# A change to a kernel

A Trainium2 kernel in raw Bass. Each change is traced through the code before it is run; then its result is given, and at the end why.

## The inputs

From the reference program:

~~~python
D_MODEL = 1024
BATCH = 1
SEQ = 128
DEPTH = 1
DEC_BATCH = 1
DEC_SEQ = 1024
PAST_LEN = 128
GRID_W = 64
GLA_HEADS = 4
GLA_KEY = D_MODEL // 2
GLA_VAL = D_MODEL
GLA_DK = GLA_KEY // GLA_HEADS
GLA_DV = GLA_VAL // GLA_HEADS
GATE_RANK = 16
GLA_TAU = 16.0
GLA_CHUNK = 64
S5_WIDTH = D_MODEL
S5_GROUP = 16
S5_GROUPS = S5_WIDTH // S5_GROUP
S5_STATE = 64
S5_CHUNK = 128
LRU_WIDTH = 3 * D_MODEL // 2
LRU_BLOCK = 128
LRU_BLOCKS = LRU_WIDTH // LRU_BLOCK
LRU_CONV = 4
LRU_C = 8.0
MLP_HIDDEN = 4 * D_MODEL
ALPHA = (2.0 * DEPTH) ** 0.25
BETA = (8.0 * DEPTH) ** -0.25
IN_WIDTHS = (GLA_KEY, GLA_KEY, GLA_VAL, GLA_VAL, 2 * GATE_RANK, S5_WIDTH, LRU_WIDTH, LRU_WIDTH, 3 * D_MODEL)
IN_COLS = sum(IN_WIDTHS)
kernel_name = "hybrid_gla_s5_rglru_flow_step"
F32 = jnp.float32
~~~

The reference program's inputs, by name, type and shape:

~~~text
x_prompt: float32 [1, 128, 1024]
x_sample: float32 [1, 1024, 1024]
state_gla: float32 [1, 1, 2, 4, 128, 256]
state_s5_re: float32 [1, 1, 2, 64, 64]
state_s5_im: float32 [1, 1, 2, 64, 64]
state_lru: float32 [1, 1, 2, 1536]
c: float32 [1, 1024]
c_ctx: float32 [1024]
w_ada: float32 [1, 1024, 6144]
b_ada: float32 [1, 6144]
w_in: float32 [1, 1024, 10272]
gla_w_gate: float32 [1, 2, 16, 512]
gla_b_gate: float32 [1, 2, 512]
gla_norm_g: float32 [1, 1024]
s5_lam_re: float32 [1, 2, 64, 64]
s5_lam_im: float32 [1, 2, 64, 64]
s5_log_step: float32 [1, 2, 64]
s5_b_re: float32 [1, 64, 64, 16]
s5_b_im: float32 [1, 64, 64, 16]
s5_c_re: float32 [1, 64, 16, 64]
s5_c_im: float32 [1, 64, 16, 64]
s5_d: float32 [1, 1024]
s5_w_glu: float32 [1, 1024, 1024]
lru_conv_w: float32 [1, 4, 1536]
lru_conv_b: float32 [1, 1536]
lru_w_a: float32 [1, 2, 12, 128, 128]
lru_b_a: float32 [1, 2, 1536]
lru_w_i: float32 [1, 2, 12, 128, 128]
lru_b_i: float32 [1, 2, 1536]
lru_lam: float32 [1, 2, 1536]
w_br_gla: float32 [1, 1024, 1024]
w_br_s5: float32 [1, 1024, 1024]
w_br_lru: float32 [1, 1536, 1024]
w_out: float32 [1, 1024, 1024]
ln1_g: float32 [1, 1024]
ln1_b: float32 [1, 1024]
ln2_g: float32 [1, 1024]
ln2_b: float32 [1, 1024]
w_mlp_in: float32 [1, 1024, 4096]
w_mlp_out: float32 [1, 4096, 1024]
~~~

## The kernel

This version passes the check below. Parts that the changes do not touch are left out, as marked.

~~~python
from contextlib import ExitStack
import numpy as np
import concourse.bass as bass
from concourse import mybir
F32 = mybir.dt.float32
F32R = mybir.dt.float32r
I32 = mybir.dt.int32
ALU = mybir.AluOpType
ACT = mybir.ActivationFunctionType
P = 128
D = 1024
KD = D // P
TC = 128
TS = 1024
T = TC + TS
NB = 3
BW = T // NB
GRID_W = 64
ROWS = TS // GRID_W
ALPHA = 2.0 ** 0.25
# ... lines 21 to 23 left out
DV = 256
RANK = 16
GLA_TAU = 16.0
GCH = 64
NPAIR = T // P
LBLK = 12
CONV = 4
LRU_C = 8.0
NMOD1 = 2 * KD
NROW = KD - 1
LXW = T + 6
LXC = 2
LXS = TC + 5
# ... lines 37 to 48 left out
UW = 1024
# ... lines 50 to 53 left out
    def __init__(self, eng, sem, i=0, per=0):
        self.eng, self.sem, self.base, self.per, self.n = eng, sem, i * per, per, 0
    def mark(self, ins):
        ins.then_inc(self.sem, 1)
        self.n += 1
# ... lines 59 to 73 left out
class Core:
    def __init__(self, nc, ctx, dram):
        self.nc, self.ctx, self.dram = nc, ctx, dram
        self.zero = ctx.enter_context(nc.sbuf_tensor("zero", [P, 1], F32))[:, 0:1]
        self.psum = ctx.enter_context(nc.psum_tensor("bank", [P, 8 * 512], F32))
        self.bank = [self.psum[:, i * 512:(i + 1) * 512] for i in range(8)]
        self.stage, self.sems = 1, []
    def sem(self, name):
        self.sems.append(self.nc.alloc_semaphore(name=f"stage{self.stage}_{name}"))
        return self.sems[-1]
# ... lines 84 to 88 left out
    def __init__(self, core, ctx, name, raw_width=UW):
        nc = core.nc
        self.core = core
# ... lines 92 to 105 left out
    def load(self, sync, u, par, src, width=UW):
# ... lines 107 to 146 left out
def modulate_and_lru(core, hhi, hlo, mod):
    nc, dram = core.nc, core.dram
    with ExitStack() as ctx:
        ctx.callback(core.end_stage)
        def sb(name, shape, dt=F32):
            return ctx.enter_context(nc.sbuf_tensor(name, shape, dt))
        def sem(name):
            return core.sem(name)
        NSR, NSC = 4, 5
        S = Stream(core, ctx, "lru")
        lw_raw = sb("lw_raw", [P, 4 * P])
# ... lines 158 to 165 stand in the diff
        s2 = sb("lru_s2", [P, LBLK, 2])
        acc = sb("lru_acc", [P, LBLK, 2])
        tiny = sb("lru_tiny", [P, 1])
        warm = sb("lru_warm", [P, 1])
        with ExitStack() as early:
            def tmp_sb(name, shape):
                return early.enter_context(nc.sbuf_tensor(name, shape, F32))
            x = tmp_sb("x", [P, KD, T])
            pos_r = tmp_sb("pos_r", [P, KD // 2, ROWS])
            pos_c = tmp_sb("pos_c", [P, KD // 2, GRID_W])
            crow = tmp_sb("crow", [P, 2, D])
            prod = tmp_sb("prod", [P, D])
            dot = tmp_sb("dot", [P, NROW, 2])
            wrow = [tmp_sb(f"wrow{s}", [P, D]) for s in range(NSR)]
# ... lines 180 to 188 left out
        at = [sb(f"at{d}", [P, T]) for d in range(2)]
        ht = [sb(f"ht{d}", [P, T]) for d in range(2)]
# ... lines 191 to 203 stand in the diff
        wrow_in = [sem(f"wrow_in{s}") for s in range(NSR)]
        wcol_in = [sem(f"wcol_in{s}") for s in range(NSC)]
# ... lines 206 to 213 stand in the diff
                sync.sem_inc(S.split_done, 2)
                def load_x(i):
# ... lines 216 to 220 left out
                def load_gates(i):
                    if i < LBLK:
# ... lines 223 to 233 stand in the diff
                    sync.dma_start(wrow[m % NSR][:], dram["w_ada_rows"][m]).then_inc(wrow_in[m % NSR], 16)
                def load_col(m):
                    if m >= NSC:
                        sync.wait_ge(col_used, m - NSC + 1)
                    sync.dma_start(wcol[m % NSC][:], dram["w_ada"][m]).then_inc(wcol_in[m % NSC], 16)
                def load_pixels(k):
                    sync.dma_start(x[:, k, :], dram["x_t"][k]).then_inc(x_in[k], 16)
                def store_y(i):
                    sync.wait_ge(y_done, i + 1)
                    sync.dma_start(dram["y_lru"][i + 1], y[:]).then_inc(y_out, 16)
                sync.dma_start(csilu[:], dram["cvec"]).then_inc(cvec_in, 16)
                load_col(0)
                sync.dma_start(crow[:].rearrange("p c d -> p (c d)"),
                               dram["crow"].rearrange("c d -> (c d)").partition_broadcast(P)).then_inc(crow_in, 16)
                for m in range(3):
                    load_row(m)
# ... lines 250 to 256 stand in the diff
                    load_pixels(k)
                load_row(4)
                load_col(5)
                load_row(5)
                load_col(6)
                load_pixels(3)
                load_row(6)
# ... lines 264 to 267 left out
                    load_pixels(k)
                load_col(8)
# ... lines 270 to 288 stand in the diff
                sync.wait_ge(y_out, 16 * LBLK)
            @block.gpsimd
            def _(pool):
# ... lines 292 to 300 left out
                for i in range(LBLK):
# ... lines 302 to 304 left out
                        S.split_lo(pool, 2 * i + 4, 0)
                    if i + 1 < LBLK:
# ... lines 307 to 320 stand in the diff
                        w = slice(k * P, (k + 1) * P)
# ... lines 322 to 331 stand in the diff
                    if i == 0:
                        pe.wait_ge(lo_done, KD * (b + 1))
                    if n >= 2:
                        pe.wait_ge(x_free, n - 1)
                    band(2 * i, b, core.bank[n % 2][:, 0:BW]).then_inc(x_mm, 1)
                def y_band(i, b):
                    if i:
# ... lines 339 to 345 stand in the diff
                        pe.wait_ge(xl_done, i + 1)
                    for g in range(first, first + count):
# ... lines 348 to 350 left out
                        if n >= 3:
                            pe.wait_ge(g_free, n - 2)
# ... lines 353 to 355 left out
                        pe.matmul(out, lw_lo[:, w], xc_hi[:, cols], start=False, stop=True).then_inc(g_mm, 1)
# ... lines 357 to 375 left out
            def _(act):
# ... lines 377 to 387 left out
                def evac_x(i, b):
# ... lines 389 to 395 left out
                    else:
                        c0 = LXS + b * BW - TC
# ... lines 398 to 444 left out
                for n in range(NB * KD):
                    b, k = divmod(n, KD)
                    act.wait_ge(h_done, n + 1)
                    act.activation(hhi[:, k, b * BW:(b + 1) * BW], h[n % 4][:], ACT.Copy).then_inc(hi_done, 1)
# ... lines 449 to 462 left out
                for i in range(LBLK):
# ... lines 464 to 476 left out
                    roots(i)
# ... lines 478 to 489 stand in the diff
                def coefficients():
                    dve.wait_ge(z_done, 2)
                    lam = params[:, :, PC_C:PC_C + 2]
                    st(dve.tensor_scalar(s1[:], z[:], 2.0, None, ALU.add))
# ... lines 494 to 506 left out
                    dve.sem_inc(c_done, 1)
                def convolve(i):
                    x = xc[i % 2]
                    dve.wait_ge(x_free, NB * (i + 1))
# ... lines 511 to 517 left out
                    ins.then_inc(conv_done, 1)
                    dve.wait_ge(conv_done, i + 1)
                def low_part(i):
                    dve.wait_ge(xh_done, i + 1)
# ... lines 522 to 553 left out
                def modulation():
                    dve.wait_ge(silu_done, 2)
                    for m in range(NROW):
                        dve.wait_ge(wrow_in[m % NSR], 16 * (m // NSR + 1))
                        for c in range(2):
                            ins = dve.scalar_tensor_tensor(prod[:], wrow[m % NSR][:], 1.0, crow[:, c, :], ALU.mult, ALU.mult,
                                                           accum_out=dot[:, m, c:c + 1])
                            ins.then_inc(row_used, 1)
                            dve.wait_ge(row_used, 2 * m + c + 1)
                    dve.wait_ge(small_in, 48)
                    for k in range(KD):
                        dve.wait_ge(x_in[k], 16)
                        xs = x[:, k, TC:].rearrange("p (r c) -> p r c", c=GRID_W)
                        dve.tensor_tensor(xs, xs, grid_table(pos_r, pos_c, k), ALU.add).then_inc(pos_done, 1)
                    bias = bada[:, 0:NMOD1].unsqueeze(2).to_broadcast([P, NMOD1, 2])
                    dve.wait_ge(col_used, NCOL)
                    st.mark(dve.tensor_tensor(mod[:, 0:NROW, :], dot[:], bias[:, 0:NROW], ALU.add))
                    st(dve.tensor_tensor(mod[:, NROW:NMOD1, :], core.bank[7][:, 0:2 * NCOL].rearrange("p (m c) -> p m c", c=2),
                                         bias[:, NROW:NMOD1], ALU.add))
                    st(dve.tensor_scalar(mod[:, KD:2 * KD, :], mod[:, KD:2 * KD, :], 1.0, None, ALU.add))
                    dve.wait_ge(pos_done, KD)
                    for n in range(NB * KD + 1):
                        if n < NB * KD:
                            b, k = divmod(n, KD)
                            if n >= 4:
                                dve.wait_ge(lo_done, n - 3)
                            lo, hi = b * BW, (b + 1) * BW
                            parts = [(0, lo, TC), (1, TC, hi)] if b == 0 else [(1, lo, hi)]
                            for c, x0, x1 in parts:
                                ins = dve.tensor_scalar(h[n % 4][:, x0 - lo:x1 - lo], x[:, k, x0:x1], mod[:, KD + k, c:c + 1],
                                                        mod[:, k, c:c + 1], ALU.mult, ALU.add)
                            ins.then_inc(h_done, 1)
                        if n:
                            b, k = divmod(n - 1, KD)
                            cols = slice(b * BW, (b + 1) * BW)
                            dve.wait_ge(hi_done, n)
                            dve.tensor_tensor(hlo[:, k, cols], h[(n - 1) % 4][:], hhi[:, k, cols].bitcast(F32),
                                              ALU.subtract).then_inc(lo_done, 1)
# ... lines 592 to 594 left out
                dve.sem_inc(zero_done, 1)
# ... lines 596 to 599 left out
                for i in range(LBLK):
# ... lines 601 to 604 left out
                    squares(i)
                    if i + 1 < LBLK:
# ... lines 607 to 618 stand in the diff
        ctx.callback(core.end_stage)
        def sb(name, shape, dt=F32):
            return ctx.enter_context(nc.sbuf_tensor(name, shape, dt))
        def sem(name):
            return core.sem(name)
        S = Stream(core, ctx, "gla")
# ... lines 625 to 641 left out
        ones = sb("ones", [P, P])
# ... lines 643 to 647 left out
        eps = sb("gla_eps", [P, 1])
# ... lines 649 to 656 left out
        y_out = [sem(f"y_out{b}") for b in range(NB)]
# ... lines 658 to 720 left out
        ITEM, FREED = {}, []
# ... lines 722 to 756 left out
        with nc.Block() as block:
# ... lines 758 to 822 left out
            def _(pe):
                def band(n):
                    u, b = divmod(n, NB)
                    if b == 0:
                        pe.wait_ge(S.split_done, u + 3)
                    if n >= 2:
                        pe.wait_ge(band_free, n - 1)
                    out = core.bank[n % 2][:, 0:BW]
                    cols = slice(b * BW, (b + 1) * BW)
                    for kk in range(KD):
                        w = slice(kk * P, (kk + 1) * P)
                        for x, (wts, r) in enumerate(((S.hi, hhi), (S.hi, hlo), (S.lo, hhi))):
                            mm = pe.matmul(out, wts[u % 2][:, w], r[:, kk, cols],
                                           start=(kk == 0 and x == 0), stop=(kk == KD - 1 and x == 2))
                    mm.then_inc(band_mm, 1)
                def item(key):
                    kind, h, d, x = key
                    n = ITEM[key]
                    if n >= 2:
                        on_dve, count = FREED[n - 2]
# ... lines 843 to 853 left out
                    elif kind == "value":
                        group = VALUES[h][x]
                        pe.wait_ge(band_free, NB * UNITS.index(("v", h, 1)) + group[-1] // NB + 1)
                        for y, n0 in enumerate(group):
                            for w in range(2):
                                c0 = y * DV + w * P
# ... lines 860 to 890 left out
                def outputs(h, s):
# ... lines 892 to 897 left out
                    for w in range(2):
# ... lines 899 to 901 left out
                        for c in inter:
                            half = c if d == 0 else 1 - c
                            t0 = n * P + half * GCH
# ... lines 905 to 1065 left out
            def _(dve):
# ... lines 1067 to 1095 left out
                def collect(h, s):
# ... lines 1097 to 1101 left out
                    psum = out_psum(s).rearrange("p (v t) -> p v t", v=2)
# ... lines 1103 to 1255 left out
def s5_and_gates(core, hhi, hlo):
    nc, dram = core.nc, core.dram
    with ExitStack() as ctx:
        ctx.callback(core.end_stage)
        def sb(name, shape, dt=F32):
            return ctx.enter_context(nc.sbuf_tensor(name, shape, dt))
        def sem(name):
            return core.sem(name)
# ... lines 1264 to 1270 left out
        S = Stream(core, ctx, "s5")
# ... lines 1272 to 1283 left out
        with ExitStack() as early:
            def tmp_sb(name, shape):
                return early.enter_context(nc.sbuf_tensor(name, shape, F32))
# ... lines 1287 to 1330 left out
        tab_in, y_out = [tab_in0, tab_in1], [y_out0, y_out1]
# ... lines 1332 to 1348 left out
        count = 2
# ... lines 1350 to 1359 left out
        with nc.Block() as block:
# ... lines 1361 to 1505 left out
            def _(pe):
                def band(n):
                    u, b = divmod(n, NB)
                    par = u % 2
                    if b == 0:
                        pe.wait_ge(S.split_done, u + 3)
                    if n >= 2:
                        pe.wait_ge(band_free, n - 1)
                    out = core.bank[n % 2][:, 0:BW]
                    cols = slice(b * BW, (b + 1) * BW)
                    for k in range(KD):
                        w = slice(k * P, (k + 1) * P)
                        for x, (wts, r) in enumerate(((S.hi, hhi), (S.hi, hlo), (S.lo, hhi))):
                            mm = pe.matmul(out, wts[par][:, w], r[:, k, cols],
                                           start=(k == 0 and x == 0), stop=(k == KD - 1 and x == 2))
                    mm.then_inc(band_done, 1)
# ... lines 1522 to 1732 left out
            def _(dve):
# ... lines 1734 to 1893 left out
                def states(n):
# ... lines 1895 to 1903 left out
                    dve.sem_inc(w_free, 1)
# ... lines 1905 to 1914 left out
                    dve.sem_inc(scan_done, 1)
# ... lines 1916 to 1925 left out
                    st.sync()
                    dve.sem_inc(rot_done, 1)
# ... lines 1928 to 1934 stand in the diff
        def sb(name, shape, dt=F32):
            return ctx.enter_context(nc.sbuf_tensor(name, shape, dt))
        def sem(name):
            return core.sem(name)
        USED0 = 9
        GLU, LRU, GLA_, S5_, OUT = range(5)
# ... lines 1941 to 1945 left out
        S = Stream(core, ctx, "mrg")
        yhi = sb("yhi", [P, LBLK, T], F32R)
# ... lines 1948 to 1956 stand in the diff
        yin_in = [sem(f"yin_in{s}") for s in range(4)]
        y_out = [sem(f"y_out{s}") for s in range(2)]
        gt_in = [sem(f"gt_in{s}") for s in range(2)]
        sq = yin_mem[:, 0:KD * BW].rearrange("p (k t) -> p k t", k=KD)
# ... lines 1961 to 1971 stand in the diff
                             "cent_done", "sq_done", "qs_done", "var_mm", "rs_done", "xh_done", "t_done", "h_hi", "lo_done",
                             "xa_done", "ahi_done", "alo_done", "out_done", "sum_s", "y_stored"))
        sd_s, ln_made = sem("sd_s"), sem("ln_made")
        x_in = [sem(f"x_in{m}") for m in range(KD)]
        WHI = [S.hi[0][:], S.hi[1][:]] + [yhi[:, n, 0:UW] for n in (8, 9, 10, 11, 0, 1)]
        WLO = [S.lo[0][:], S.lo[1][:]] + [ylo[:, n, 0:UW] for n in (8, 9, 10, 11, 0, 1)]
# ... lines 1978 to 2028 left out
        def band_cols(b):
            return slice(b * BW, (b + 1) * BW)
# ... lines 2031 to 2033 left out
        for ph, name, off in ((LRU, "y_lru", 1), (GLA_, "y_gla", 2), (S5_, "y_s5", 0)):
# ... lines 2035 to 2048 left out
        def fill_act(act, n, src=None, slot=None, f=None):
# ... lines 2050 to 2062 left out
            act.activation(dst, src, ACT.Copy).then_inc(hi_f, 1)
        def fill_dve(dve, n, src=None, slot=None, f=None):
# ... lines 2065 to 2072 left out
        with nc.Block() as block:
            @block.sync
            def _(sync):
                S.prime(sync)
                sync.sem_inc(used, USED0)
# ... lines 2078 to 2087 stand in the diff
                def lru_units(m):
# ... lines 2089 to 2109 stand in the diff
                    sync.wait_ge(filled, FILL[OUT] + m + 1)
                    sync.dma_start(x1[:, m, :], dram["x_t"][m]).then_inc(x_in[m], 16)
# ... lines 2112 to 2127 left out
                for b in range(NB):
                    for half in range(2):
                        ks = slice(half * KD // 2, (half + 1) * KD // 2)
                        sync.wait_ge(out_done, KD * b + KD // 2 * (half + 1))
                        sync.dma_start(dram["y"].rearrange("k p t -> p k t")[:, ks, band_cols(b)],
                                       x1[:, ks, band_cols(b)]).then_inc(y_stored, 16)
# ... lines 2134 to 2140 stand in the diff
                with pool.Fori(0, 4) as i:
                    for j in range(2):
# ... lines 2143 to 2148 left out
                for ph in (GLA_, S5_):
                    with pool.Fori(0, 4) as i:
# ... lines 2151 to 2156 stand in the diff
                                       ALU.subtract).then_inc(S.split_done, 1)
            @block.tensor
            def _(pe):
                def tile_product(ph, i, j):
                    order = ORDER[ph]
                    pe.wait_ge(S.bank_free[j], 12 * ph + 3 * i + 3)
                    for k, slot in enumerate(order):
# ... lines 2164 to 2169 left out
                        pe.wait_ge(filled, FILL[ph] + k + 1)
# ... lines 2171 to 2183 left out
                def ready(n):
# ... lines 2185 to 2190 left out
                    else:
                        eng, count = FREED[n - 6]
                        pe.wait_ge(act_free if eng == "act" else dve_free, count)
# ... lines 2194 to 2207 left out
                def visit(n):
                    kind, i, x, b, u = VISITS[n]
                    ready(n)
                    if kind == "out":
                        if x == 0:
                            pe.wait_ge(alo_done, EVAC[i, HG - 1, b])
                        products(n, range(HG), 0, HG - 1, HG * (x % 2), yhi[:, KD:], ylo[:, KD:])
                    else:
# ... lines 2216 to 2225 stand in the diff
                ready(1)
                products(1, range(KD - 1), 0, KD - 1, 0, yhi, ylo)
                products(0, [KD - 1], 0, KD - 1, 0, yhi, ylo)
                products(1, [KD - 1], 0, KD - 1, 0, yhi, ylo)
# ... lines 2230 to 2252 left out
            def _(act):
                def issue_s5(k):
# ... lines 2255 to 2266 stand in the diff
                for m in range(KD):
                    if m < 2:
                        act.wait_ge(filled, KD)
                    else:
                        act.wait_ge(y_out[m % 2], 16 * (m // 2))
# ... lines 2272 to 2278 left out
                    act.dma_start(dram["y_s5"][m], gt[m % 2][:]).then_inc(y_out[m % 2], 16)
# ... lines 2280 to 2283 left out
                def unit_hi(u):
# ... lines 2285 to 2291 left out
                    act.activation(WHI[SLOT[u]], S.raw[u % 2], ACT.Copy).then_inc(S.hi_done, 1)
# ... lines 2293 to 2327 left out
                def rstd(q):
                    act.wait_ge(var_mm, q + 1)
                    if q:
                        act.wait_ge(xh_done, KD * q)
                    act.activation(sd, core.bank[7][:, 0:BW], ACT.Ln, bias=eps[:, 0:1]).then_inc(sd_s, 1)
                    act.wait_ge(sd_s, q + 1)
                    act.activation(sd, sd, ACT.Exp, scale=-0.5).then_inc(rs_done, 1)
                def high(b, ks):
                    for k in ks:
                        act.wait_ge(xh_done, KD * b + k + 1)
# ... lines 2338 to 2341 left out
                    for k in ks:
                        act.wait_ge(t_done, KD * b + k + 1)
                        act.activation(yhi[:, k, band_cols(b)], sq[:, k, :], ACT.Copy).then_inc(h_hi, 1)
                def residual(b, k):
                    act.wait_ge(t_done, KD * b + k + 1)
                    xk = x1[:, k, band_cols(b)]
                    act.activation(xk, xk, ACT.Identity, scale=ga[:, k:k + 1], bias=ba[:, k:k + 1]).then_inc(xa_done, 1)
                def final(b, k):
                    act.wait_ge(xh_done, KD * (NB + b) + k + 1)
                    xk = x1[:, k, band_cols(b)]
                    act.activation(xk, xk, ACT.Identity, scale=lnp[:, 2, k:k + 1], bias=lnp[:, 3, k:k + 1]).then_inc(out_done, 1)
                for m in range(KD):
# ... lines 2354 to 2356 left out
                    act.wait_ge(merged_done, m + 1)
                    if m >= 4:
# ... lines 2359 to 2368 stand in the diff
                    if b == 2 and x == 0:
                        high(0, (6, 7))
# ... lines 2371 to 2410 left out
            def _(dve):
# ... lines 2412 to 2415 left out
                for m in range(KD):
                    dve.wait_ge(S.bank_free[m % 2], 3 * (m // 2) + 6)
                    gm = gt[m % 2][:]
                    tmp = x1[:, m % 2, :]
                    st(dve.tensor_tensor(tmp, yhi[:, m, :].bitcast(F32), ylo[:, m, :].bitcast(F32), ALU.add))
                    dve.tensor_tensor(gm, gm, tmp, ALU.mult).then_inc(glu_done, 1)
                    dve.wait_ge(glu_done, m + 1)
                    if m < 4:
# ... lines 2424 to 2436 stand in the diff
                    dve.wait_ge(used, USED0 + USED[ph] + k * (m + 1))
                    dve.wait_ge(gt_in[par], 16 * (4 * (ph - 1) + m // 2 + 1))
                    for b in range(NB):
                        cols = slice(b * BW, (b + 1) * BW)
                        bk, dst, g = core.bank[3 * par + b][:, 0:BW], x1[:, m, cols], gt[par][:, cols]
                        if ph == LRU:
                            ins = dve.tensor_tensor(dst, bk, g, ALU.mult)
                            ins.then_inc(S.bank_free[par], 1)
                        else:
                            st(dve.tensor_tensor(g, bk, g, ALU.mult))
                            dve.tensor_tensor(dst, dst, g, ALU.add).then_inc(S.bank_free[par], 1)
                    dve.wait_ge(S.bank_free[par], 3 * (4 * ph + m // 2) + 6)
# ... lines 2449 to 2459 stand in the diff
                    gated(GLA_, m)
# ... lines 2461 to 2466 stand in the diff
                    if m == KD - 2:
# ... lines 2468 to 2473 stand in the diff
                    m = VISITS[n][2]
                    dve.wait_ge(x_in[m], 16)
                    xs = x1[:, m, TC:].rearrange("p (r c) -> p r c", c=GRID_W)
                    dve.tensor_tensor(xs, xs, grid_table(pos_r, pos_c, m), ALU.add).then_inc(pos_added, 1)
                def add_sum(m, b, first):
                    xs = xsum[:, band_cols(b)]
# ... lines 2480 to 2483 left out
                def combine(n):
# ... lines 2485 to 2489 left out
                    dve.scalar_tensor_tensor(xk, xk, ALPHA, mt[n % 2], ALU.mult, ALU.add).then_inc(mixed, 1)
                    dve.wait_ge(mixed, n + 1)
                    add_sum(m, b, n % KD == 0)
                    if n % KD == KD - 1:
                        dve.sem_inc(xs_done, 1)
                def centre(q, b):
                    dve.wait_ge(mean_mm, q + 1)
# ... lines 2497 to 2500 left out
                def spread(q):
                    dve.wait_ge(sq_done, 2 * q + 2)
                    if q:
                        dve.wait_ge(var_mm, q)
                    for half in (4, 2):
                        st(dve.tensor_tensor(sq[:, 0:half], sq[:, 0:half], sq[:, half:2 * half], ALU.add))
                    dve.tensor_tensor(qs, sq[:, 0], sq[:, 1], ALU.add).then_inc(qs_done, 1)
                def scaled(q, b, k):
                    if k == 0:
                        dve.wait_ge(rs_done, q + 1)
                    xk = x1[:, k, band_cols(b)]
                    dve.tensor_tensor(xk, xk, sd, ALU.mult).then_inc(xh_done, 1)
                def low(b, k):
                    dve.wait_ge(h_hi, KD * b + k + 1)
                    dve.tensor_tensor(ylo[:, k, band_cols(b)], sq[:, k, :], yhi[:, k, band_cols(b)].bitcast(F32),
                                      ALU.subtract).then_inc(lo_done, 1)
                def evac_in(n):
# ... lines 2518 to 2525 stand in the diff
                    kind, i, m, b, u = VISITS[n]
# ... lines 2527 to 2529 left out
                    for c, c0, c1 in parts(b):
                        ins = dve.scalar_tensor_tensor(x1[:, m, c0:c1], core.bank[n % 6][:, c0 - b * BW:c1 - b * BW],
                                                       mod[:, 5 * KD + m, c:c + 1], x1[:, m, c0:c1], ALU.mult, ALU.add)
                    ins.then_inc(dve_free, 1)
                    if i == NHG - 1:
                        dve.wait_ge(dve_free, FREED[n][1])
                        add_sum(m, b, m == 0)
                        if m == KD - 1:
                            dve.sem_inc(xs_done, 1)
# ... lines 2539 to 2593 left out
def build(nc, dram):
    with ExitStack() as ctx:
        core = Core(nc, ctx, dram)
        mod = ctx.enter_context(nc.sbuf_tensor("mod", [P, 6 * KD, 2], F32))
        with ExitStack() as hctx:
            hhi = hctx.enter_context(nc.sbuf_tensor("hhi", [P, KD, T], F32R))
            hlo = hctx.enter_context(nc.sbuf_tensor("hlo", [P, KD, T], F32R))
            modulate_and_lru(core, hhi, hlo, mod)
# ... lines 2602 to 2609 stand in the diff
def tables():
    quarter = D // 4
# ... lines 2612 to 2621 left out
def layout(a):
# ... lines 2623 to 2625 left out
    part = [w_in[:, cols[n]:cols[n + 1]] for n in range(9)]
    q, k, v, r, glr, u, lx, ly, gates = part
# ... lines 2628 to 2635 stand in the diff
    ulx, uly, ug = units(lx, slice(None)), units(ly, slice(None)), units(gates, slice(None))
    out["lru_units"] = np.stack([ulx, uly], axis=1).reshape(2 * LBLK, P, UW)
    wa, wi = f["lru_w_a"][0], f["lru_w_i"][0]
    out["lru_w"] = np.ascontiguousarray(np.stack([wa[0], wi[0], wa[1], wi[1]], axis=1).transpose(0, 2, 1, 3)).reshape(LBLK, P, 4 * P)
    def rows(m):
        return m.reshape(-1, LBLK, P)
# ... lines 2642 to 2672 left out
    st = np.stack([f["state_s5_re"][0, 0], f["state_s5_im"][0, 0]])
# ... lines 2674 to 2698 left out
    arrays, dram = {}, {}
    for name, a in layout(inputs).items():
        arrays[f"in_{name}"] = a
        dram[name] = nc.dram_tensor(f"in_{name}", a.shape, mybir.dt.from_np(a.dtype), kind="ExternalInput").ap()
    for name, shape in SCRATCH.items():
        dram[name] = nc.dram_tensor(f"mid_{name}", shape, F32, kind="Internal").ap()
    for name, shape in OUTPUTS.items():
        dram[name] = nc.dram_tensor(f"out_{name}", shape, F32, kind="ExternalOutput").ap()
# ... lines 2707 to 2713 left out
~~~

## The check

Each version is built for the chip and then run in the instruction-level simulator with its race detector on. The run must end, and the outputs must be finite and agree with the reference within bounds. A version can fail by a data race, a semaphore race, a deadlock, NaN or inf, wrong values, a read of memory that it has not written, or a refusal by the build. The simulator fills memory that was never written with NaN and refuses most reads of bytes that still belong to an earlier tile.

## Change 1, to the kernel above

~~~diff
--- before.py
+++ after.py
@@ -158,8 +158,7 @@
         lw_hi = sb("lw_hi", [P, 4 * P], F32R)
         lw_lo = sb("lw_lo", [P, 4 * P], F32R)
         params = sb("lru_params", [P, LBLK, NPC])
-        ada = [sb(f"ada{s}", [P, UW]) for s in range(NB)]
-        bada = sb("bada", [P, 6 * KD])
+        bada = sb("bada", [P, NMOD1])
         csilu = sb("csilu", [P, KD, 2])
         z = sb("lru_z", [P, LBLK, 2])
         s1 = sb("lru_s1", [P, LBLK, 2])
@@ -191,13 +190,12 @@
         y = sb("lru_y", [P, T])
         fin = sb("lru_fin", [P, 2, LBLK])
         (params_in, lw_in, lw_hi_done, lw_done, zero_done, z_done, c_done, dve_s, act_s, x_mm, x_free, y_mm,
-         y_free, g_mm, g_free, ada_used, conv_done, xh_done, xl_done, tanh_done, s_done, f_done, b_done, dir_done, y_done,
-         y_out, fin_out, mod_done) = (
+         y_free, g_mm, g_free, conv_done, xh_done, xl_done, tanh_done, s_done, f_done, b_done, dir_done, y_done,
+         y_out, fin_out) = (
             sem(n) for n in (
                 "params_in", "lw_in", "lw_hi_done", "lw_done", "zero_done", "z_done", "c_done", "dve_s", "act_s",
-                "x_mm", "x_free", "y_mm", "y_free", "g_mm", "g_free", "ada_used", "conv_done", "xh_done", "xl_done",
-                "tanh_done", "s_done", "f_done", "b_done", "dir_done", "y_done", "y_out", "fin_out", "mod_done"))
-        ada_in = [sem(f"ada_in{s}") for s in range(NB)]
+                "x_mm", "x_free", "y_mm", "y_free", "g_mm", "g_free", "conv_done", "xh_done", "xl_done",
+                "tanh_done", "s_done", "f_done", "b_done", "dir_done", "y_done", "y_out", "fin_out"))
         cvec_in, small_in, crow_in, silu_done, row_used, col_used, pos_done, h_done, hi_done, lo_done = (
             sem(n) for n in ("cvec_in", "small_in", "crow_in", "silu_done", "row_used", "col_used", "pos_done", "h_done", "hi_done",
                              "lo_done"))
@@ -206,8 +204,6 @@
         x_in = [sem(f"x_in{k}") for k in range(KD)]
         GN = 4 * NB
         NCOL = NMOD1 - NROW
-        NLATE = 6 * KD - NMOD1
-        LATE_BANK = (3, 4, 7)
         with nc.Block() as block:
             @block.sync
             def _(sync):
@@ -223,11 +219,6 @@
                         if i:
                             sync.wait_ge(lw_done, i)
                         sync.dma_start(lw_raw[:], dram["lru_w"][i]).then_inc(lw_in, 16)
-                def load_ada(i):
-                    for a in range(NB * i, min(NB * i + NB, NLATE)):
-                        if i:
-                            sync.wait_ge(ada_used, a - NB + 1)
-                        sync.dma_start(ada[a % NB][:], dram["w_ada"][NCOL + a]).then_inc(ada_in[a % NB], 16)
                 def load_row(m):
                     if m >= NSR:
                         sync.wait_ge(row_used, 2 * (m - NSR + 1))
@@ -250,7 +241,7 @@
                     load_col(m + 1)
                 load_row(3)
                 load_col(4)
-                sync.dma_start(bada[:], dram["bada"]).then_inc(small_in, 16)
+                sync.dma_start(bada[:], dram["bada"][:, 0:NMOD1]).then_inc(small_in, 16)
                 sync.dma_start(pos_r[:], dram["pos_r"]).then_inc(small_in, 16)
                 sync.dma_start(pos_c[:], dram["pos_c"]).then_inc(small_in, 16)
                 for k in range(3):
@@ -270,19 +261,16 @@
                 load_y(0)
                 sync.dma_start(params[:, :, 0:PC_NEG], dram["lru_params"]).then_inc(params_in, 16)
                 load_gates(0)
-                load_ada(0)
                 load_x(1)
                 load_y(1)
                 load_x(2)
                 load_gates(1)
-                load_ada(1)
                 for i in range(LBLK):
                     if i:
                         store_y(i - 1)
                     load_y(i + 2)
                     load_x(i + 3)
                     load_gates(i + 2)
-                    load_ada(i + 2)
                 store_y(LBLK - 1)
                 sync.dma_start(dram["new_lru"], fin[:]).then_inc(fin_out, 16)
                 sync.wait_ge(fin_out, 16)
@@ -307,14 +295,8 @@
                         gates_lo(i + 1)
             @block.tensor
             def _(pe):
-                def late(a):
-                    pe.wait_ge(ada_in[a % NB], 16 * (a // NB + 1))
-                    c0 = BW + 2 * (a // NB)
-                    return [(core.bank[LATE_BANK[a % NB]][:, c0:c0 + 2], ada[a % NB][:, k * P:(k + 1) * P], csilu[:, k, :]) for k in range(KD)]
-                def band(u, b, out, a=NLATE):
+                def band(u, b, out):
                     cols = slice(b * BW, (b + 1) * BW)
-                    if a < NLATE:
-                        part = late(a)
                     if b == 0:
                         pe.wait_ge(S.split_done, u + 3)
                     for k in range(KD):
@@ -322,10 +304,6 @@
                         for n, (wts, r) in enumerate(((S.hi, hhi), (S.hi, hlo), (S.lo, hhi))):
                             mm = pe.matmul(out, wts[u % 2][:, w], r[:, k, cols],
                                            start=(k == 0 and n == 0), stop=(k == KD - 1 and n == 2))
-                        if a < NLATE:
-                            ins = pe.matmul(part[k][0], part[k][1], part[k][2], start=(k == 0), stop=(k == KD - 1))
-                    if a < NLATE:
-                        ins.then_inc(ada_used, 1)
                     return mm
                 def x_band(i, b):
                     n = NB * i + b
@@ -339,7 +317,7 @@
                         pe.wait_ge(y_free, NB * (i - 1) + min(b + 2, NB))
                         if b == NB - 1:
                             pe.wait_ge(g_free, GN * i)
-                    band(2 * i + 1, b, core.bank[2 + b][:, 0:BW], NB * (i - 1) + b if i else NLATE).then_inc(y_mm, 1)
+                    band(2 * i + 1, b, core.bank[2 + b][:, 0:BW]).then_inc(y_mm, 1)
                 def gates(i, first, count):
                     if first == 0:
                         pe.wait_ge(lw_done, i + 1)
@@ -478,12 +456,6 @@
                     if i + 1 < LBLK:
                         evac_y(i + 1)
                         act.activation(warm[:], tiny[:], ACT.Sigmoid)
-                act.wait_ge(ada_used, NLATE)
-                for b in range(NB):
-                    count = (NLATE - b + NB - 1) // NB
-                    act.activation(mod[:, NMOD1 + b:6 * KD:NB, :],
-                                   core.bank[LATE_BANK[b]][:, BW:BW + 2 * count].rearrange("p (m c) -> p m c", c=2),
-                                   ACT.Copy).then_inc(mod_done, 1)
             @block.vector
             def _(dve):
                 st = Chain(dve, dve_s)
@@ -607,12 +579,6 @@
                         low_part(i + 1)
                     scans(i)
                     combine(i)
-                dve.wait_ge(mod_done, NB)
-                rest = mod[:, NMOD1:6 * KD, :]
-                dve.tensor_tensor(rest, rest, bada[:, NMOD1:6 * KD].unsqueeze(2).to_broadcast([P, NLATE, 2]),
-                                  ALU.add).then_inc(mod_done, 1)
-                dve.wait_ge(mod_done, NB + 1)
-                dve.tensor_scalar(mod[:, 4 * KD:5 * KD, :], mod[:, 4 * KD:5 * KD, :], 1.0, None, ALU.add)
 def gla(core, hhi, hlo):
     nc, dram = core.nc, core.dram
     with ExitStack() as ctx:
@@ -1928,7 +1894,7 @@
                 for n in range(NBT):
                     output_weights(n)
                     states(n)
-def merge_and_mlp(core, mod, x1, xsum):
+def merge_and_mlp(core, mod, x1):
     nc, dram = core.nc, core.dram
     with ExitStack() as ctx:
         ctx.callback(core.end_stage)
@@ -1948,9 +1914,18 @@
         ylo = sb("ylo", [P, LBLK, T], F32R)
         yin_mem = sb("yin", [P, 4 * T])
         yin = [yin_mem[:, s * T:(s + 1) * T] for s in range(4)]
-        pos_r = sb("mrg_pos_r", [P, KD // 2, ROWS])
-        pos_c = sb("mrg_pos_c", [P, KD // 2, GRID_W])
-        pos_in, pos_done = sem("pos_in"), sem("pos_done")
+        scr = sb("mrg_scr", [P, 3 * D])
+        crow, wrow = scr[:, 0:2 * D], scr[:, 2 * D:3 * D]
+        junk = core.psum[:, 6 * 512:8 * 512]
+        NLATE = 6 * KD - NMOD1
+        dot, bada = sb("mrg_dot", [P, NLATE, 2]), sb("mrg_bada", [P, NLATE])
+        crow_in, crow_silu, row_in, row_used, bada_in = (
+            sem(n) for n in ("crow_in", "crow_silu", "row_in", "row_used", "bada_in"))
+        xsum, asq = scr[:, 0:T], scr[:, T:T + BW]
+        grids = scr[:, T + BW:T + BW + KD // 2 * (ROWS + GRID_W)]
+        pos_r = grids[:, 0:KD // 2 * ROWS].rearrange("p (k n) -> p k n", k=KD // 2)
+        pos_c = grids[:, KD // 2 * ROWS:].rearrange("p (k n) -> p k n", k=KD // 2)
+        pos_in = sem("pos_in")
         gt = [sb(f"gt{s}", [P, T]) for s in range(2)]
         (used, filled, hi_f, glu_done, dve_s, merged_done) = (
             sem(n) for n in ("used", "filled", "hi_f", "glu_done", "dve_s", "merged_done"))
@@ -1961,11 +1936,12 @@
         mt = [yin_mem[:, (KD + n) * BW:(KD + n + 1) * BW] for n in range(2)]
         qs, sd = (yin_mem[:, (KD + 2 + n) * BW:(KD + 3 + n) * BW] for n in range(2))
         rl = gt
-        asq = sb("mlp_sq", [P, BW])
-        ones, eps = sb("ln_ones", [P, P]), sb("ln_eps", [P, 1])
-        lnp = sb("ln_params", [P, 4, KD])
-        ga, ba = sb("ln_ga", [P, KD]), sb("ln_ba", [P, KD])
-        gmod, bmod = sb("ln_gm", [P, KD, 2]), sb("ln_bm", [P, KD, 2])
+        eps = sb("ln_eps", [P, 1])
+        small = scr[:, 2 * D:]
+        ones = small[:, 0:P]
+        lnp = small[:, P:P + 4 * KD].rearrange("p (n k) -> p n k", n=4)
+        ga, ba = (small[:, P + n * KD:P + (n + 1) * KD] for n in (4, 5))
+        gmod, bmod = (small[:, P + n * KD:P + (n + 2) * KD].rearrange("p (k c) -> p k c", c=2) for n in (6, 8))
         (ln_in, const_done, vis_mm, act_free, dve_free, mixed, pos_added, xs_done, mean_mm, cent_done, sq_done, qs_done, var_mm,
          rs_done, xh_done, t_done, h_hi, lo_done, xa_done, ahi_done, alo_done, out_done, sum_s, y_stored) = (
             sem(n) for n in ("ln_in", "const_done", "vis_mm", "act_free", "dve_free", "mixed", "pos_added", "xs_done", "mean_mm",
@@ -2078,10 +2054,6 @@
                 with sync.Fori(0, 4) as i:
                     for j in range(2):
                         S.load(sync, 2 * i + j, j, dram["w_glu"][bass.ds(2 * i + j, 1)].rearrange("a p n -> (a p) n"))
-                sync.dma_start(pos_r[:], dram["pos_r"]).then_inc(pos_in, 16)
-                sync.dma_start(pos_c[:], dram["pos_c"]).then_inc(pos_in, 16)
-                for n, name in enumerate(("ln1_g", "ln1_b", "ln2_g", "ln2_b")):
-                    sync.dma_start(lnp[:, n, :], dram[name]).then_inc(ln_in, 16)
                 def tile_of(src, idx, q, par):
                     sync.wait_ge(S.bank_free[par], 3 * q + 3)
                     sync.dma_start(gt[par][:], dram[src][bass.ds(idx, 1)].rearrange("a p n -> (a p) n")).then_inc(gt_in[par], 16)
@@ -2089,21 +2061,37 @@
                     w = dram["w_br_lru"][bass.ds(m, 1)].rearrange("a p n -> (a p) n")
                     S.load(sync, UNIT[LRU] + 2 * m, 0, w[:, 0:UW])
                     S.load(sync, UNIT[LRU] + 2 * m + 1, 1, w[:, UW:UW + 4 * P], 4 * P)
+                def load_row(a, used_rows):
+                    if used_rows is not None:
+                        sync.wait_ge(row_used, used_rows)
+                    sync.dma_start(wrow, dram["w_ada_rows"][bass.ds(NROW + a, 1)].rearrange("a p n -> (a p) n")).then_inc(row_in, 16)
                 lru_units(0)
                 for s in range(2):
                     sync.wait_ge(y_out[s], 16 * (KD // 2))
                 tile_of("gates", 2 * KD, 4, 0)
+                load_row(0, None)
+                load_row(1, 2)
                 lru_units(1)
                 tile_of("gates", 2 * KD + 1, 4, 1)
+                load_row(2, 4)
+                load_row(3, 6)
                 with sync.Fori(1, 4) as i:
                     for j in range(2):
                         lru_units(2 * i + j)
                         tile_of("gates", 2 * KD + 2 * i + j, 4 + i, j)
-                for ph, w, src, t0 in ((GLA_, "w_br_gla", "gates", 0), (S5_, "w_br_s5", "gates", KD)):
+                        for x in range(2):
+                            load_row(4 * i + 2 * j + x, 8 * i + 4 * j + 2 * x)
+                for ph, w, src, t0, a0 in ((GLA_, "w_br_gla", "gates", 0, 2 * KD), (S5_, "w_br_s5", "gates", KD, 3 * KD)):
                     with sync.Fori(0, 4) as i:
                         for j in range(2):
                             S.load(sync, UNIT[ph] + 2 * i + j, j, dram[w][bass.ds(2 * i + j, 1)].rearrange("a p n -> (a p) n"))
                             tile_of(src, t0 + 2 * i + j, 4 * ph + i, j)
+                            load_row(a0 + 2 * i + j, 2 * a0 + 4 * i + 2 * j)
+                sync.wait_ge(row_used, 2 * NLATE)
+                sync.dma_start(pos_r, dram["pos_r"]).then_inc(pos_in, 16)
+                sync.dma_start(pos_c, dram["pos_c"]).then_inc(pos_in, 16)
+                for n, name in enumerate(("ln1_g", "ln1_b", "ln2_g", "ln2_b")):
+                    sync.dma_start(lnp[:, n, :], dram[name]).then_inc(ln_in, 16)
                 def load(u):
                     S.load(sync, u, u % 2, source(u))
                 def load_x(m):
@@ -2134,7 +2122,6 @@
                 sync.wait_ge(y_stored, 32 * NB)
             @block.gpsimd
             def _(pool):
-                pool.memset(ones[:], 1.0 / D).then_inc(const_done, 1)
                 pool.memset(eps[:], LN_EPS).then_inc(const_done, 1)
                 def split(u, par, q, used_at, width=UW):
                     S.split(pool, u, par, q, None, width, (used, used_at + USED0))
@@ -2151,6 +2138,8 @@
                         for j in range(2):
                             extra = 4 if ph == GLA_ and j == 0 else 0
                             split(UNIT[ph] + 2 * i + j, j, UNIT[ph] // 2 + i, USED[ph] + 16 * i + 8 * j - 8 + extra)
+                pool.wait_ge(row_used, 2 * NLATE)
+                pool.memset(ones, 1.0 / D).then_inc(const_done, 1)
                 for u in range(U0, END):
                     pool.wait_ge(S.hi_done, u + 1)
                     pool.tensor_tensor(WLO[SLOT[u]], S.raw[u % 2], WHI[SLOT[u]].bitcast(F32),
@@ -2216,10 +2205,10 @@
                         products(n, range(KD), 0, KD - 1, 0, yhi, ylo)
                 def mean(q, b):
                     pe.wait_ge(xs_done, q + 1)
-                    pe.matmul(core.bank[6][:, 0:BW], ones[:], xsum[:, band_cols(b)], start=True, stop=True).then_inc(mean_mm, 1)
+                    pe.matmul(core.bank[6][:, 0:BW], ones, xsum[:, band_cols(b)], start=True, stop=True).then_inc(mean_mm, 1)
                 def variance(q):
                     pe.wait_ge(qs_done, q + 1)
-                    pe.matmul(core.bank[7][:, 0:BW], ones[:], qs, start=True, stop=True).then_inc(var_mm, 1)
+                    pe.matmul(core.bank[7][:, 0:BW], ones, qs, start=True, stop=True).then_inc(var_mm, 1)
                 pe.wait_ge(const_done, 2)
                 ready(0)
                 products(0, range(KD - 1), 0, KD - 1, 0, yhi, ylo)
@@ -2255,12 +2244,16 @@
                     act.dma_start(yin[k % 4][:], dram["y_d"][k * P:(k + 1) * P].rearrange("p t c -> p (t c)")).then_inc(yin_in[k % 4], 16)
                 for k in range(4):
                     issue_s5(k)
+                act.dma_start(crow, dram["crow"].rearrange("c d -> (c d)").partition_broadcast(P)).then_inc(crow_in, 16)
+                act.dma_start(bada[:], dram["bada"][:, NMOD1:6 * KD]).then_inc(bada_in, 16)
                 for k in range(KD):
                     if k >= 2 and k + 2 < KD:
                         act.wait_ge(filled, k - 1)
                         issue_s5(k + 2)
                     act.wait_ge(yin_in[k % 4], 16 * (k // 4 + 1))
                     fill_act(act, None, turned(yin[k % 4]), k, k)
+                act.wait_ge(crow_in, 16)
+                act.activation(crow, crow, ACT.Silu).then_inc(crow_silu, 1)
                 for n in range(4):
                     act.wait_ge(filled, n + 5)
                     issue(act, n)
@@ -2359,10 +2352,10 @@
                         act.wait_ge(used, last_use(S5_, m))
                     fill_act(act, None, x1[:, m, :], m, FILL[OUT] + m)
                 act.wait_ge(const_done, 2)
-                act.wait_ge(ln_made, 1)
                 act.wait_ge(filled, FILL[OUT])
                 unit_hi(U0 + 2)
                 unit_hi(U0 + 3)
+                act.wait_ge(ln_made, 1)
                 for n in range(NB * KD):
                     mix(n)
                     b, x = divmod(n, KD)
@@ -2424,13 +2417,26 @@
                         fill_dve(dve, m)
                 for n in range(4, 12):
                     fill_dve(dve, n)
-                dve.wait_ge(ln_in, 64)
-                st.mark(dve.tensor_scalar(ga[:], lnp[:, 0, :], ALPHA, None, ALU.mult))
-                st.mark(dve.tensor_scalar(ba[:], lnp[:, 1, :], ALPHA, None, ALU.mult))
-                st.mark(dve.tensor_tensor(gmod[:], mod[:, 4 * KD:5 * KD, :], lnp[:, 0, :].unsqueeze(2).to_broadcast([P, KD, 2]), ALU.mult))
-                st(dve.tensor_tensor(bmod[:], mod[:, 4 * KD:5 * KD, :], lnp[:, 1, :].unsqueeze(2).to_broadcast([P, KD, 2]), ALU.mult))
-                st(dve.tensor_tensor(bmod[:], bmod[:], mod[:, 3 * KD:4 * KD, :], ALU.add))
-                dve.sem_inc(ln_made, 1)
+                def dots(a):
+                    if a == 0:
+                        dve.wait_ge(crow_silu, 1)
+                    dve.wait_ge(row_in, 16 * a + 16)
+                    for c in range(2):
+                        dve.scalar_tensor_tensor(junk, wrow, 1.0, crow[:, c * D:(c + 1) * D], ALU.mult, ALU.mult,
+                                                 accum_out=dot[:, a, c:c + 1]).then_inc(row_used, 1)
+                        dve.wait_ge(row_used, 2 * a + c + 1)
+                def modulation():
+                    dve.wait_ge(bada_in, 16)
+                    st(dve.tensor_tensor(mod[:, NMOD1:6 * KD, :], dot[:], bada[:].unsqueeze(2).to_broadcast([P, NLATE, 2]), ALU.add))
+                    st(dve.tensor_scalar(mod[:, 4 * KD:5 * KD, :], mod[:, 4 * KD:5 * KD, :], 1.0, None, ALU.add))
+                def norm_vectors():
+                    dve.wait_ge(ln_in, 64)
+                    st.mark(dve.tensor_scalar(ga, lnp[:, 0, :], ALPHA, None, ALU.mult))
+                    st.mark(dve.tensor_scalar(ba, lnp[:, 1, :], ALPHA, None, ALU.mult))
+                    st.mark(dve.tensor_tensor(gmod, mod[:, 4 * KD:5 * KD, :], lnp[:, 0, :].unsqueeze(2).to_broadcast([P, KD, 2]), ALU.mult))
+                    st(dve.tensor_tensor(bmod, mod[:, 4 * KD:5 * KD, :], lnp[:, 1, :].unsqueeze(2).to_broadcast([P, KD, 2]), ALU.mult))
+                    st(dve.tensor_tensor(bmod, bmod, mod[:, 3 * KD:4 * KD, :], ALU.add))
+                    dve.sem_inc(ln_made, 1)
                 def gated(ph, m):
                     k = len(ORDER[ph])
                     par = m % 2
@@ -2449,11 +2455,14 @@
                     if ph == S5_:
                         dve.sem_inc(merged_done, 1)
                 for m in range(KD):
+                    dots(2 * m)
+                    dots(2 * m + 1)
                     if m == KD - 1:
                         for n in range(12, 20):
                             fill_dve(dve, n)
                     gated(LRU, m)
                 for m in range(KD):
+                    dots(2 * KD + m)
                     if m == KD - 1:
                         for n in range(24, 28):
                             fill_dve(dve, n)
@@ -2461,6 +2470,9 @@
                     if m < 4:
                         fill_dve(dve, 20 + m)
                 for m in range(KD):
+                    dots(3 * KD + m)
+                    if m == KD - 1:
+                        modulation()
                     gated(S5_, m)
                     if m < 4:
                         fill_dve(dve, None, x1[:, m, :], m, FILL[OUT] + m)
@@ -2468,6 +2480,7 @@
                         for n in range(4, KD - 1):
                             fill_dve(dve, None, x1[:, n, :], n, FILL[OUT] + n)
                 fill_dve(dve, None, x1[:, KD - 1, :], KD - 1, FILL[OUT] + KD - 1)
+                norm_vectors()
                 dve.wait_ge(pos_in, 32)
                 su = Chain(dve, sum_s)
                 def add_grid(n):
@@ -2518,8 +2531,8 @@
                     kind, i, j, b, u = VISITS[n]
                     dve.wait_ge(ahi_done, EVAC[i, j, b])
                     r = rl[j % 2][:, band_cols(b)]
-                    st(dve.tensor_tensor(asq[:], r, r, ALU.mult))
-                    dve.tensor_tensor(ylo[:, KD + j, band_cols(b)], asq[:], yhi[:, KD + j, band_cols(b)].bitcast(F32),
+                    st(dve.tensor_tensor(asq, r, r, ALU.mult))
+                    dve.tensor_tensor(ylo[:, KD + j, band_cols(b)], asq, yhi[:, KD + j, band_cols(b)].bitcast(F32),
                                       ALU.subtract).then_inc(alo_done, 1)
                     dve.wait_ge(alo_done, EVAC[i, j, b])
                 def evac_out(n):
@@ -2602,8 +2615,7 @@
             gla(core, hhi, hlo)
             s5_and_gates(core, hhi, hlo)
         x1 = ctx.enter_context(nc.sbuf_tensor("x1", [P, KD, T], F32))
-        xsum = ctx.enter_context(nc.sbuf_tensor("xsum", [P, T], F32))
-        merge_and_mlp(core, mod, x1, xsum)
+        merge_and_mlp(core, mod, x1)
 def units(w, tiles):
     k, m = w.shape
     return np.ascontiguousarray(w.reshape(k // P, P, m // P, P).transpose(2, 1, 0, 3)).reshape(m // P, P, k)[tiles]
@@ -2628,8 +2640,9 @@
     out = tables()
     out["cvec"] = np.ascontiguousarray(np.stack([f["c_ctx"], f["c"][0]], axis=1).reshape(KD, P, 2).transpose(1, 0, 2))
     out["bada"] = np.ascontiguousarray(f["b_ada"][0].reshape(6 * KD, P).T)
-    out["w_ada"] = units(f["w_ada"][0], slice(NROW, None))
-    out["w_ada_rows"] = np.ascontiguousarray(f["w_ada"][0][:, 0:NROW * P].T).reshape(NROW, P, D)
+    out["w_ada"] = units(f["w_ada"][0], slice(NROW, NMOD1))
+    rows_t = np.ascontiguousarray(f["w_ada"][0].T).reshape(6 * KD, P, D)
+    out["w_ada_rows"] = np.concatenate([rows_t[0:NROW], rows_t[NMOD1:]])
     out["crow"] = np.ascontiguousarray(np.stack([f["c_ctx"], f["c"][0]]))
     x = np.concatenate([f["x_prompt"][0], f["x_sample"][0]], axis=0)
     out["x_t"] = np.ascontiguousarray(x.T).reshape(KD, P, T)
~~~

### Trace

1. Hunks in order.
   - Stage 1: `ada`, `ada_in`, `ada_used`, `mod_done`, `late` and the final `mod` ops go. `bada` shrinks to `NMOD1` = 16 columns.
   - `merge_and_mlp` loses its `xsum` argument. New `scr` [P,3072] holds `crow`, `wrow`, then `xsum`, `asq`, grids, `ones`, `lnp`, `ga`, `ba`, `gmod`, `bmod`. `junk` is banks 6 and 7. `dot`, `bada` and five semaphores are added.
   - Sync: rows are loaded in the three branch phases; pos and ln loads move after them.
   - Pool: the `ones` memset moves. PE: `ones` becomes a view.
   - ACT: crow and bada DMAs, Silu, `ln_made` wait moved.
   - DVE: `dots`, `modulation`, `norm_vectors`.
   - Host: `w_ada` is shortened and `w_ada_rows` extended.

2. Stage 1 removal. `NCOL` = 9, and `units(..., slice(NROW, NMOD1))` gives 9 tiles, all that `load_col` needs. The first 7 rows are unchanged. Column sums read `core.bank[7][:, 0:2 * NCOL]` and `bias` uses `bada[:, 0:NMOD1]`, matching the narrower DMA. The removed waits guarded only `ada`, the late bank columns and `mod[:, 16:48]`. Printed stage-1 readers use `mod[:, 0:16]`. Closed.

3. Row indices. `rows_t[0:7]` plus `rows_t[16:]` is 39 rows; `NROW + a` for a = 0..31 reaches 7..38, which is `mod` slot 16+a. Row p holds the weights of output (16+a)*128+p over natural d, and `crow` is also in natural d order. In the LRU loop i=1, j=0, x=0 gives a=4, wait 8; i=3, j=1, x=1 gives a=15, wait 24+4+2=30. GLA starts a=16, wait 32; S5 ends a=24+6+1=31, wait 48+12+2=62. Every wait is 2a.

4. Can `row_in` be met by mixed DMAs? `load_row(a)` waits `row_used` 2a, which follows DVE's `row_in` wait of 16a. One row is in flight at a time, so 16a+16 means row a is fully landed, the full-count condition that the Trainium skill gives under DMA: Bandwidth & Descriptors. `dots` waits after each of its two ops, so `junk` rewrites and `dot` reads are ordered too. `crow` lands (`crow_in` 16), Silu raises `crow_silu`, and DVE waits for it before a=0.

5. Is `junk` legal and free of collisions? It is fp32, 1024 columns, two whole banks, written by VectorE, which may write 4-byte dtypes to PSUM. Both tensor inputs are SBUF at partition 0. `gated` uses banks `3 * par + b`, 0..5. Banks 6 and 7 are next written by `mean` and `variance`, behind `xs_done` and `qs_done`, which DVE raises after all dots. The printed lines show no other writer there in this stage.

6. Overlays in `scr`, in floats: `xsum` 0..1152, `asq` 1152..1536, grids 1536..1856 (4*80=320), all inside `crow` (0..2048). `ones` is 2048..2176, `lnp` to 2208, `ga` to 2216, `ba` to 2224, `gmod` to 2240, `bmod` to 2256. They are disjoint. Grid and ln DMAs follow `sync.wait_ge(row_used, 2 * NLATE)` = 64, and the Pool memset follows the same wait; 64 is reached only after the last dot. `xsum` and `asq` are written by DVE after it passed that value. No write meets a live `crow` or `wrow`.

7. Deadlock at the first row: sync blocks in `load_row(1, 2)` before `lru_units(1)`. `dots(0)` comes after the GLU loop and fills 4..11. GLU units and LRU units 0 and 1 are already loaded, and Silu's own wait is only for its DMA. LRU tile 1 is not a visible requirement of fills for LRU itself; the bodies of `issue` and `fill_dve` are left out.

8. Middle and last trips. At LRU m=7, DVE has finished `gated` 0..6. Row 14 sits behind `lru_units(7)`, whose raw slots need tile 6's units split, which needs PE finished with tile 5. Tile 7's three banks need `gated(5)`. All are earlier work. The fills for n = 12..19 sit after `dots(15)`, and tile 7 itself does not need them. GLA m=4: row 20 needs raw slot 0 free, so unit 2 split, so PE done with GLA tile 0, whose slots were filled at LRU m=7. S5 m=7: row 31 needs `gated(S5_, 5)` through `tile_of`, already done. No cycle.

9. Tail. Pool waits for 64 only after its S5 splits, so `gated` is not starved. Sync then loads ln values before U0 units. ACT's `unit_hi(U0 + 2)` now precedes `ln_made`; it needs Pool to pass the memset and sync to pass ln loads, neither of which waits on ACT's later work. `norm_vectors` raises `ln_made` after its DMA wait. `const_done` reaches 2 from eps and ones, and the waits ask for 2.

10. Readers of the late `mod`. `modulation` runs at S5 m=7 after `dots(31)` and `bada_in` 16, with st waits. The +1 on `4 * KD` slots follows. ACT's `mix` follows `ln_made`, later on DVE. `evac_out` is DVE itself. The old stage-1 values have no visible reader between.

11. Space. Visible total per partition: x1 36864, yhi+ylo 110592, yin 18432, scr 12288, gt 9216, mod 384, dot 256, bada 128, zero and eps 8: 188168. A stream of raw, hi and lo pairs at `UW` adds 24576, giving 212744. The skill's SBUF page leaves about 208 KiB, 212992 bytes. It fits narrowly, if the left-out lines allocate nothing else; the stream's allocations are themselves left out. Growth over before: 12672 added, 8256 removed, 4416 net. This does not close fully, but nothing printed exceeds the limit.

12. Weighing. Row, overlay and semaphore counts close. The riskiest new access is the reuse of `scr` by DMA and Pool while dots read it, closed by `sync.wait_ge(row_used, 2 * NLATE)` and its Pool twin. The remaining doubt is the tight space sum. The forecast is a pass.

Verdict before the run: it passes the check (chance of passing: 77 in 100).

### Result

The version passed the check. It also gave the right result on a Trainium2 chip.

## Why change 1 passed

A near version failed with a data race:

~~~text
RaceCondition: Single-core race (core 0)
WRITE(mrg_scr) without proper synchronization with prior op WRITE(mrg_scr) which is Pool instruction #288, but this WRITE is only synchronized with Pool instructions through #287. The current op is SDMA packets on HWDGE queue of SP (qSPDynamicHW) engines 0,1,2,3,4,5,6,7,8,9,10,11,12,13,14,15 (#744 on engine 0).
Prior Instruction I-16696 :  PL Memset wait:S[stage4_row_used]>=64 out=[dt.float32@mrg_scr_set+1792:[[3072, 128], [1, 128]]] mode=Const constant=981467136  update:S[stage4_const_done]++1
[cut]
~~~

From that version to this one:

~~~diff
--- before.py
+++ after.py
@@ -1938,5 +1938,5 @@
         rl = gt
         eps = sb("ln_eps", [P, 1])
-        small = scr[:, 2 * D - 2 * P:]
+        small = scr[:, 2 * D:]
         ones = small[:, 0:P]
         lnp = small[:, P:P + 4 * KD].rearrange("p (n k) -> p n k", n=4)
~~~

The tightest place is the packing of `scr`. `grids` starts at `T + BW` = 1536 and holds 4·(16+64) = 320 columns, so it ends at 1856; `pos_c` is 1600..1856. With `small = scr[:, 2 * D:]`, `ones` is 2048..2176 and the last small vector ends at 2256, so the late residents do not overlap.

The near version had `small = scr[:, 2 * D - 2 * P:]`. That puts `ones` at 1792..1920, and columns 1792..1856 belong to `pos_c` too. The message names Memset I-16696 at offset 1792, 128 wide, waiting for `row_used` 64. The other write is an SP-queue DMA whose destination is not printed; it is likely the `pos_c` load, the only printed late load that meets those columns.

Both writers wait for `row_used` 64, and sync never waits for `const_done` before its DMAs, so the memset and the DMA are unordered. The rule comes from the message and the code: a Pool memset and an SP DMA that write shared bytes need an order between them, such as a wait of one on the other, and a common predecessor gives none. The passing version has the same missing order, but its memset and DMAs touch separate columns. Reuse of the old `crow` and `wrow` bytes is covered by `sync.wait_ge(row_used, 2 * NLATE)` and the matching Pool wait.

The trace in hindsight. The forecast was right. Step 6 decided it: it listed the intervals of `scr` and found them disjoint, which is exactly what the near version broke. Step 12 credits only the two `row_used` waits; the near run had the memset's wait for 64 and still raced, so the disjoint columns of step 6 are needed as well. The pass settles the space sum of step 11, which rested on left-out stream allocations, and the doubts of steps 7 and 8, where the bodies of `issue`, `fill_dve` and the GLA slot order are left out. Step 5 could see only the printed users of banks 6 and 7.

To carry over. When several late buffers are packed as views into one reused tensor, write out every interval: a common wait that retires the old contents does not order a Pool memset against an SP DMA if their new views overlap.
